# A change to a kernel

A Trainium2 kernel in raw Bass for eight cores. Each change is traced through the code before it is run; then its result is given, and at the end why.

## The inputs

From the reference program:

~~~python
D_MODEL = 2048
BATCH = 2
SEQ = 8192
DEPTH = 1
CHUNK = 64
D_MIX = D_MODEL
CONV_WIDTH = D_MIX // 2
CONV_HEADS = 8
CONV_HEAD_DIM = CONV_WIDTH // CONV_HEADS
CONV_K = 3
POOL_WIDTH = D_MIX - CONV_WIDTH
POOL_WINDOWS = (2, 4, 8, 16)
N_POOL_GROUPS = len(POOL_WINDOWS)
POOL_GROUP_DIM = POOL_WIDTH // N_POOL_GROUPS
IN_PROJ_WIDTH = 3 * CONV_WIDTH + POOL_WIDTH
D_FF = ((8 * D_MODEL // 3 + 255) // 256) * 256
EPS = 1e-6
kernel_name = "hybrid_shortconv_multiscale_pool_block"
def setup_inputs(seed: int = 0) -> dict:
    key = jax.random.key(seed)
    ks = jax.random.split(key, 16)
    L = DEPTH
    def nrm(k, shape, fan_in):
        return jax.random.normal(k, shape, jnp.float32) * (fan_in ** -0.5)
    def gain(k, shape):
        return 1.0 + 0.05 * jax.random.normal(k, shape, jnp.float32)
    return {
        "x": jax.random.normal(ks[0], (BATCH, SEQ, D_MODEL), jnp.float32),
        "ln_mix_pre": gain(ks[1], (L, D_MODEL)),
        "w_in": nrm(ks[2], (L, D_MODEL, IN_PROJ_WIDTH), D_MODEL),
        "conv_w": nrm(ks[3], (L, CONV_K, CONV_WIDTH), CONV_K),
        "pool_w": nrm(ks[4], (L, N_POOL_GROUPS, POOL_GROUP_DIM, POOL_GROUP_DIM), POOL_GROUP_DIM),
        "pool_scale": gain(ks[5], (L, POOL_WIDTH)),
        "w_out": nrm(ks[6], (L, D_MIX, D_MODEL), D_MIX),
        "ln_mix_post": gain(ks[7], (L, D_MODEL)),
        "ln_ffn_pre": gain(ks[8], (L, D_MODEL)),
        "w_gate": nrm(ks[9], (L, D_MODEL, D_FF), D_MODEL),
        "w_up": nrm(ks[10], (L, D_MODEL, D_FF), D_MODEL),
        "w_down": nrm(ks[11], (L, D_FF, D_MODEL), D_FF),
        "ln_ffn_post": gain(ks[12], (L, D_MODEL)),
    }
~~~

## The kernel

This version passes the check below. Parts that the changes do not touch are left out, as marked.

~~~python
import numpy as np
import concourse.bass as bass
import concourse.mybir as mybir
from concourse.bass_utils import run_bass_kernel_spmd
from contextlib import ExitStack
F32 = mybir.dt.float32
BF16 = mybir.dt.bfloat16
AF = mybir.ActivationFunctionType
ALU = mybir.AluOpType
N_CORES = 8
D = 2048
KC = 16
TT = 512
# ... lines 14 to 17 left out
FC = 44
# ... lines 19 to 24 left out
        self.sem, self.n, self.value = sem, 0, {}
    def tick(self, *events):
        self.n += 1
        for ev in events:
            self.value[ev] = self.n
        return 1
# ... lines 31 to 35 left out
    def at(self, *event):
        return self.value[event] if PASS["real"] else 1
# ... lines 38 to 41 left out
    def then_inc(self, sem, n):
        return self
class Queue:
    def __init__(self, engine):
        self.engine, self.past = engine, {}
    def wait_ge(self, sem, value):
        if self.engine is None or self.past.get(sem.name, 0) >= value:
            return
        self.past[sem.name] = value
        self.engine.wait_ge(sem, value)
    def matmul(self, out, **kw):
        return self.engine.matmul(out, **kw) if self.engine is not None else Nothing()
# ... lines 54 to 67 left out
        self.slots, self.turn, self.of, self.before, self.holder = list(slots), 0, {}, {}, {}
# ... lines 69 to 82 left out
        self.holder[s] = key
        return s
    def give(self, *key):
        self.kept.discard(self.of[key])
    def restart(self):
        self.turn, self.holder, self.kept = 0, {}, set()
def std_plan():
    plan, ns, nx, ng = {}, 0, 0, 0
    for m in range(1, 8 * STD_P + 1):
        st, x1, xg, closed = [], [], [], False
# ... lines 93 to 105 left out
        plan[m] = (st, closed, x1, xg)
    assert ns == KC
# ... lines 108 to 118 stand in the diff
    return ("std", p, par if f == 0 else 0, f, z)
def unit_stages():
    stages = []
    for p in range(2):
        for j in range(8):
            stages += [("in", p, j, 0), ("in", p, j, 1)]
        for h in range(2):
            stages += [("out", p, h, i) for i in range(8)]
        stages += [("std", p, 0, f, z) for f in range(STD_P) for z in range(2)]
        stages += [("std", p, 1, 0, z) for z in range(2)]
        for n in range(NG):
            stages.append(("gu", p, n))
# ... lines 131 to 151 stand in the diff
    xt = nc.dram_tensor("xt", [NTILE, 128, KC, TT], F32, kind="ExternalInput").ap()
    xhalo_d = nc.dram_tensor("xhalo_d", [128, KC, HALO], F32, kind="ExternalInput").ap()
    consts_d = nc.dram_tensor("consts", [128, NCONST], F32, kind="ExternalInput").ap()
    w_in_d = nc.dram_tensor("wst_in", [16, 128, 4096], F32, kind="ExternalInput").ap()
# ... lines 156 to 164 left out
    with ExitStack() as es:
        def sb(name, shape, dt):
            return es.enter_context(nc.sbuf_tensor(name, shape, dt))
        def count(name):
            return Count(es.enter_context(nc.semaphore(name)))
        XG = sb("XG", [128, 56, TT], BF16)
        F0 = sb("F0", [128, FC, TT], BF16)
        F1 = sb("F1", [128, FC, TT], BF16)
        units = [sb(f"unit{i}", [128, 4096], BF16) for i in range(5)]
        Tt = [sb(f"tt{i}", [128, TT], F32) for i in range(10)]
# ... lines 175 to 183 left out
        mm, ac, dv = count("mm_done"), count("act_done"), count("vec_done")
# ... lines 185 to 188 left out
        y_out = [count(f"y_out{i}") for i in range(8)]
# ... lines 190 to 197 left out
        block = es.enter_context(nc.Block())
        bank_ring, sq_ring, sc_ring = Ring(range(8)), Ring(range(4)), Ring((4, 5))
        gt_ring = Ring((0, 1, 2, 3, 4, 5, 6, 9))
        rings = [bank_ring, sq_ring, sc_ring, gt_ring]
        def ps(*key):
            return banks[bank_ring.of[key]]
# ... lines 204 to 214 left out
        def xg(par, k):
            return XG[:, 16 * par + k, :]
# ... lines 217 to 244 left out
        def mov(i):
            return f32v(F1[:, 2 * i:2 * i + 2, :])
# ... lines 247 to 253 left out
        def unit(st):
            return units[SLOT[st]]
        def unit_at(st):
            return unit_in[SLOT[st]]
        def quad(st, n):
            return unit(st)[:, 1024 * n:1024 * n + 1024]
        def SQ(z, n):
# ... lines 261 to 266 stand in the diff
        def tensor_program(q):
            def bank(*key, keep=False):
                b = bank_ring.take(*key, keep=keep)
                old = bank_ring.before[key]
                if old is not None and ac.has("bank", *old):
                    q.wait_ge(ac.sem, ac.at("bank", *old))
                if old is not None and dv.has("bank", *old):
                    q.wait_ge(dv.sem, dv.at("bank", *old))
                return banks[b]
            def unit_ready(st):
                q.wait_ge(unit_at(st).sem, unit_at(st).at(*st))
            def ones_mm(out, rhs, first, end):
                return q.matmul(out, lhsT=ones[:], rhs=rhs, start=first, stop=end)
            def first_norm(t):
                b = bank("x_stat", t, keep=True)
                for kc in range(KC):
                    src = ac if kc % 2 == 0 else dv
                    q.wait_ge(src.sem, src.at("x_sq", t, kc))
                    ones_mm(b[:], sqv("x_sq", t, kc), kc == 0, kc == KC - 1).then_inc(
                        mm.sem, mm.tick(("x_stat", t, kc), ("sq", "x_sq", t, kc)))
                bank_ring.give("x_stat", t)
            def in_stage(p):
                def cols(s):
                    j = SEQ[s][1]
# ... lines 291 to 299 stand in the diff
                        for k in range(KC):
                            i = q.matmul(b[:, 16 * hi:16 * hi + HALO], lhsT=wv(st, k, col), rhs=xgh[:, k, :],
                                         start=k == 0, stop=k == KC - 1)
                    i.then_inc(mm.sem, mm.tick(("halo", s)))
                def M(s, part):
                    par, j = SEQ[s]
                    if p == 0 and s == 0:
                        if part == 1:
                            return
                        bs = {c[0]: bank("in", p, s, c[0]) for c in cols(s)}
                        for two in (cols(s)[:2], cols(s)[2:]):
                            unit_ready(two[0][1])
                            for k in range(KC):
                                q.wait_ge(dv.sem, dv.at("xg", p, par, k))
# ... lines 314 to 317 left out
                    else:
                        for name, st, col in cols(s)[2 * part:2 * part + 2]:
                            b = bank("in", p, s, name)
                            unit_ready(st)
                            for k in range(KC):
                                q.wait_ge(dv.sem, dv.at("xg", p, par, k))
                                i = q.matmul(b[:], lhsT=wv(st, k, col), rhs=xg(par, k), start=k == 0, stop=k == KC - 1)
# ... lines 325 to 341 stand in the diff
                        acc_stats("rs3", 0, 1)
                    M(s, 1)
            def head_stats(p, s):
                par, j = SEQ[s]
                b = bank("hst", p, s)
                q.wait_ge(ac.sem, ac.at("y_sq", p, s))
                ones_mm(b[:], sqv("y_sq", p, s), True, True).then_inc(mm.sem, mm.tick(("hst", p, s), ("sq", "y_sq", p, s)))
                if j % 2 == 1:
                    g = j // 2
                    for e2 in range(2):
                        b = bank("yp", p, s, e2)
                        q.wait_ge(dv.sem, dv.at("pl", p, par, j))
                        q.wait_ge(poolw_in.sem, poolw_in.at("poolw", p))
                        for k in range(2):
                            i = q.matmul(b[:], lhsT=poolw[:, g, k, e2 * 128:(e2 + 1) * 128], rhs=PL(4 * par + (2 * g + k) % 4),
                                         start=k == 0, stop=k == 1)
                        i.then_inc(mm.sem, mm.tick(("yp", p, s, e2)))
            def pool_stats(p, s):
                if SEQ[s][1] % 2 != 1:
                    return
                b = bank("pst", p, s)
                for e2 in range(2):
                    q.wait_ge(ac.sem, ac.at("yp_sq", p, s, e2))
                    ones_mm(b[:], sqv("yp_sq", p, s, e2), e2 == 0, e2 == 1).then_inc(
                        mm.sem, mm.tick(("pst", p, s, e2), ("sq", "yp_sq", p, s, e2)))
            def acc_stats(what, p, par):
                b = bank(what, p, par)
                q.wait_ge(dv.sem, dv.at("acc_out", what, p, par))
                ones_mm(b[:], sqv("acc_out", what, p, par), True, True).then_inc(
                    mm.sem, mm.tick((what, p, par), ("sq", "acc_out", what, p, par)))
            def chain_stat(p, par, i):
                b = bank("cst", p, par, keep=True) if i == 0 else ps("cst", p, par)
                q.wait_ge(ac.sem, ac.at("x1_sq", p, par, i))
                ones_mm(b[:], csq(i), i == 0, i == KC - 1).then_inc(mm.sem, mm.tick(("cst", p, par, i)))
# ... lines 376 to 394 stand in the diff
                        acc_stats("rs1", p, 0)
# ... lines 396 to 398 left out
            def std_tile(p, par):
                m = 0
                for f in STD_F[par]:
                    for e2 in range(2):
                        for z in range(2):
# ... lines 404 to 406 left out
                            for h in range(2):
# ... lines 408 to 411 left out
                                if h == 1:
                                    i.then_inc(mm.sem, mm.tick(("std", p, par, f, e2, z), ("unit", *st)))
                                if par == 0:
                                    m += 1
                                    if m == 2:
# ... lines 417 to 427 stand in the diff
                    if n < NG:
# ... lines 429 to 456 stand in the diff
                        q.wait_ge(ac.sem, ac.at("nx_sq", t, kc))
                        ones_mm(b[:], sqv("nx_sq", t, kc), kc == 0, kc == KC - 1).then_inc(
                            mm.sem, mm.tick(("nx_stat", t, kc), ("sq", "nx_sq", t, kc)))
                        if kc == KC - 1:
                            bank_ring.give("nx_stat", t)
            def dn_tile(p, par):
                for c in range(8):
                    bs = [bank("dn", p, par, 2 * c), bank("dn", p, par, 2 * c + 1)]
                    for ch in range(3):
# ... lines 466 to 469 left out
                        for e2 in range(2):
# ... lines 471 to 474 left out
                            done = [("dn", p, par, 2 * c + e2)] if ch == 2 else [("dn_part", p, par, c, ch, e2)]
# ... lines 476 to 497 left out
        def scalar_program(q):
            def act(func, out, in_, *done, scale=1.0, bias=0.0):
                if func == AF.Copy:
                    return q.activation(out=out, in_=in_, func=func).then_inc(ac.sem, ac.tick(*done))
                return q.activation(out=out, in_=in_, func=func, scale=scale, bias=bias).then_inc(ac.sem, ac.tick(*done))
            def rsqrt(bank_key, n, out, *done):
                cols = out.shape[1]
                act(AF.Ln, out, ps(*bank_key)[:, 0:cols], ("bank", *bank_key), scale=1.0 / n, bias=EPS)
# ... lines 506 to 536 left out
            def heads(p, s):
                par, j = SEQ[s]
                out = sc_take("head", p, s)
                q.wait_ge(mm.sem, mm.at("hst", p, s))
                rsqrt(("hst", p, s), 128, out[:], ("head", p, s))
# ... lines 542 to 549 stand in the diff
            def pools(p, s):
                if SEQ[s][1] % 2 != 1:
                    return
                out = sc_take("pool", p, s)
                q.wait_ge(mm.sem, mm.at("pst", p, s, 1))
                rsqrt(("pst", p, s), 256, out[:], ("pool_rs", p, s))
            def in_stage(p):
                def E0(s):
# ... lines 558 to 567 stand in the diff
                            q.wait_ge(dv.sem, dv.at("pp", p, s - 1))
                        act(AF.Copy, small[:, 0:2], ps("halo", s)[:, 14:16], ("haloC", s))
                    else:
                        if s >= 1:
# ... lines 572 to 575 left out
                        q.wait_ge(dv.sem, dv.at("cu", p, s))
# ... lines 577 to 579 left out
                def E1(s):
# ... lines 581 to 584 left out
                    if s >= 1:
                        q.wait_ge(dv.sem, dv.at("pl", p, *SEQ[s - 1]))
                    act(AF.Copy, vb[:, 16:16 + TT], ps("in", p, s, "v")[:], ("v", p, s), ("bank", "in", p, s, "v"))
                    out = sq_take("y_sq", p, s)
                    q.wait_ge(dv.sem, dv.at("y", p, s))
                    act(AF.Square, out, mov(2 + s % 2), ("y_sq", p, s))
                    if t == 0:
                        act(AF.Copy, vb[:, 0:16], ps("halo", s)[:, 32:48], ("v0", p, s), ("bank", "halo", s))
                    else:
                        q.wait_ge(ac.sem, ac.at("carry_v", t - 1, j))
                        act(AF.Copy, vb[:, 0:16], carry_v[:, j, :], ("v0", p, s))
                    if t < NTILE - 1:
                        q.wait_ge(ac.sem, ac.at("v0", p, s))
                        act(AF.Copy, carry_v[:, j, :], vb[:, TT:TT + 16], ("carry_v", t, j))
                if p == 1:
                    q.wait_ge(dv.sem, dv.at("xg", 1, 1, KC - 1))
                for s in range(16):
                    if p == 0 and s == 1:
                        first_norm(1)
# ... lines 604 to 613 stand in the diff
                rsqrt((what, p, par), D, out[:], (what, p, par))
# ... lines 615 to 634 left out
                    q.wait_ge(mm.sem, mm.at("yp", p, 15, 1))
# ... lines 636 to 645 left out
            def chain_rsqrt(p, par):
                q.wait_ge(mm.sem, mm.at("cst", p, par, KC - 1))
                rsqrt(("cst", p, par), D, Tt[1][:], ("rs2", p, par))
# ... lines 649 to 656 stand in the diff
                        acc_rsqrt("rs1", p, 0, Tt[0])
# ... lines 658 to 665 left out
            def std_tile(p, par):
                def silu(n):
                    f, e2 = HALVES[par][n]
# ... lines 669 to 673 left out
                    q.wait_ge(mm.sem, mm.at("std", p, par, f, e2, 0))
                    act(AF.Silu, Tt[(4, 9)[n % 2]][:], ps("std", p, par, f, e2, 0)[:], ("silu", p, par, n),
                        ("bank", "std", p, par, f, e2, 0))
# ... lines 677 to 702 left out
                        q.wait_ge(mm.sem, mm.at("P1", p, n))
                        act(AF.Copy, out[:], ps("a", p, n)[:], ("s1", p, n))
                        out = gt_take("s5", p, n)
                        q.wait_ge(mm.sem, mm.at("P5", p, n))
                        act(AF.Copy, out[:], ps("b", p, n)[:], ("s5", p, n))
                    if n >= 1:
                        q.wait_ge(mm.sem, mm.at("P4", p, n - 1))
# ... lines 710 to 713 left out
                    q.wait_ge(mm.sem, mm.at("P6", p, n))
# ... lines 715 to 748 left out
            q.wait_ge(halo_in.sem, halo_in.at("halo"))
# ... lines 750 to 764 left out
        def vector_program(q):
            def tt(out, in0, in1, op, *done):
                return q.tensor_tensor(out=out, in0=in0, in1=in1, op=op).then_inc(dv.sem, dv.tick(*done))
# ... lines 768 to 770 left out
            def own():
                q.wait_ge(dv.sem, dv.n)
# ... lines 773 to 788 left out
            def pools(p, s):
                par, j = SEQ[s]
                if j % 2 != 1:
                    return
                q.wait_ge(ac.sem, ac.at("pool_rs", p, s))
                for e2 in range(2):
                    c = j - 1 + e2
                    if p == 1 and par == 1 and c < 8:
                        q.wait_ge(y_out[c // 4].sem, y_out[c // 4].at("y", 0, 1, c // 4))
                    stt(mixed(par, 8 + c), mov(4 + e2), cst(C_PSC + c), sc("pool", p, s)[:], ALU.mult,
                        ("mixed", p, par, 8 + c), ("pool", p, s, e2), ("sc", "pool", p, s))
            def in_stage(p):
                cu, vb, sA, sB, pp = wide(0), wide(1), wide(2), wide(3), mov(1)
# ... lines 802 to 814 stand in the diff
                    own()
                    q.tensor_scalar(out=pp, in0=cu[:, 2:2 + TT], scalar1=cst(C_CONV + 16 + j), scalar2=None, op0=ALU.mult).then_inc(
                        dv.sem, dv.tick(("pp0", p, s)))
# ... lines 818 to 823 left out
                def E1(s):
# ... lines 825 to 846 left out
                    if g >= 3:
# ... lines 848 to 855 stand in the diff
                    if t == 0:
                        own()
# ... lines 858 to 876 stand in the diff
                key = (what, p, par, i)
# ... lines 878 to 882 left out
                else:
                    out = ("acc_out", {"out": "rs1", "dn": "rs3"}[what], p, par)
                    old = sq_ring.before.get(out)
# ... lines 886 to 901 left out
            def chain_xf(p, par, i):
# ... lines 903 to 908 left out
                stt(xg(par, i), xs(i, par), cst(C_G2 + i), Tt[1][:], ALU.mult, ("xf", p, par, i))
# ... lines 910 to 917 stand in the diff
                        chain_start(p, 0)
# ... lines 919 to 927 left out
            def std_tile(p, par):
                def gated(n):
                    f, e2 = HALVES[par][n]
                    q.wait_ge(mm.sem, mm.at("std", p, par, f, e2, 1))
                    q.wait_ge(ac.sem, ac.at("silu", p, par, n))
                    tt(ffa(par, 2 * f + e2), ps("std", p, par, f, e2, 1)[:], Tt[(4, 9)[n % 2]][:], ALU.mult,
                       ("ff", p, par, 2 * f + e2), ("std_end", p, par), ("bank", "std", p, par, f, e2, 1))
# ... lines 935 to 961 left out
                def sums_a(n):
                    st, z = ("gu", p, n), n % 2
                    q.wait_ge(unit_at(st).sem, unit_at(st).at(*st))
                    if n >= 2:
                        q.wait_ge(mm.sem, mm.at("P6", p, n - 2))
                    tt(SQ(z, 0), quad(st, 2), quad(st, 3), ALU.add, ("S1", p, n))
                    own()
                    tt(SQ(z, 1), SQ(z, 0), quad(st, 0), ALU.subtract, ("S2", p, n))
                    tt(quad(st, 2), quad(st, 0), quad(st, 2), ALU.subtract, ("S3", p, n))
                def sums_b(n):
                    st = ("gu", p, n)
                    q.wait_ge(mm.sem, mm.at("P1", p, n))
# ... lines 974 to 980 left out
                q.wait_ge(mm.sem, mm.at("unit", *BEFORE_SUMS[p]))
# ... lines 982 to 984 left out
                q.wait_ge(mm.sem, mm.at("std", p, 1, *HALVES[1][-1], 1))
# ... lines 986 to 990 left out
                        q.wait_ge(mm.sem, mm.at("P7", p, n - 1))
# ... lines 992 to 1003 left out
                        q.wait_ge(mm.sem, mm.at("P4", p, n - 1))
# ... lines 1005 to 1009 left out
                    q.wait_ge(mm.sem, mm.at("P2", p, n))
# ... lines 1011 to 1014 left out
                    q.wait_ge(mm.sem, mm.at("P3", p, n))
# ... lines 1016 to 1021 left out
            def tail_scale(p, par, i):
                q.wait_ge(ac.sem, ac.at("e", "dn", p, par, i))
                stt(ffv(par, i), ffv(par, i), cst(C_G3 + i), Tt[3][:], ALU.mult, ("fs", p, par, i))
# ... lines 1025 to 1034 left out
                    q.wait_ge(mm.sem, mm.at("P4", p, NG - 1))
# ... lines 1036 to 1073 left out
        def gpsimd_program(q):
            state = {"load": 0, "conv": 0}
# ... lines 1076 to 1082 stand in the diff
                    q.wait_ge(mm.sem, mm.at("unit", *old))
                if st[0] == "in":
# ... lines 1085 to 1124 left out
                    q.wait_ge(mm.sem, mm.at("dn", 0, 0, KC - 1))
# ... lines 1126 to 1128 left out
            def conv_dn(u):
                c, i = divmod(u, 4)
                convert(wd_bf[c][:, i * 2816:(i + 1) * 2816].rearrange("p (a b) -> p a b", b=1408),
                        w_dn_d[c][:, i * 2816:(i + 1) * 2816].rearrange("p (a b) -> p a b", b=1408), "wd", c, i)
            def add_y(p, par, n):
                q.wait_ge(x1_out[par][n].sem, x1_out[par][n].at("x1", p, par, n))
                q.wait_ge(dv.sem, dv.at("fs", p, par, 2 * n + 1))
                q.dma_start(out=yT[2 * p + par][:, 2 * n:2 * n + 2, :], in_=ffv2(par, n), accum_op=ALU.add).then_inc(
                    y_out[n].sem, y_out[n].landed(("y", p, par, n)))
            gone = set()
            done()
            load_pw(0)
            for p in range(2):
# ... lines 1142 to 1148 stand in the diff
                        conv_out(CONV_OUT_AT.index(s))
# ... lines 1150 to 1157 stand in the diff
                for n in range(NG):
                    if n >= 1:
                        done(("gu", p, n - 1))
# ... lines 1161 to 1174 stand in the diff
                        if p == 0 and h == 1 and c == 3:
# ... lines 1176 to 1178 left out
        def sync_program(q):
            def load_x(t, n, where, *ev):
                c = x_in[where][n]
                q.dma_start(out=xs2(n, where), in_=xt[t][:, 2 * n:2 * n + 2, :]).then_inc(c.sem, c.landed(ev))
# ... lines 1183 to 1196 left out
            q.dma_start(out=xhalo[:], in_=xhalo_d).then_inc(halo_in.sem, halo_in.landed(("halo",)))
            for n in range(8):
                load_x(0, n, 0, "x", 0, n)
            for n in range(8):
                q.wait_ge(dv.sem, dv.at("xg", 0, 0, 2 * n + 1))
# ... lines 1202 to 1216 stand in the diff
                for n in range(4, 8):
# ... lines 1218 to 1242 left out
                            q.wait_ge(dv.sem, dv.at("xg", 1, 0, n - 2))
                        load_chunk(2, n, (6, 9)[n % 2], "op", 0, n)
                if p == 1:
                    q.wait_ge(mm.sem, mm.at("P4", 1, NG - 1))
# ... lines 1247 to 1252 left out
                        q.wait_ge(dv.sem, dv.at("xg", 1, 1, n - 4) if n >= 4 else dv.at("xg", 1, 0, KC - 1))
# ... lines 1254 to 1290 left out
def _host_layout(x, ln_mix_pre, w_in, conv_w, pool_w, pool_scale, w_out, ln_mix_post,
# ... lines 1292 to 1295 left out
    w_in_p = w_in.reshape(D, 4, 8, 128)[:, [1, 2, 3, 0]].transpose(0, 2, 1, 3).reshape(D, 4096)
# ... lines 1297 to 1299 left out
        np.stack([wg, wu], axis=0).transpose(4, 0, 3, 5, 1, 2, 6).reshape(44, 128, 4096))
    def stage_major(w, ncol):
# ... lines 1302 to 1308 stand in the diff
        wd.reshape(44, 128, 8, 256).transpose(2, 1, 0, 3).reshape(8, 128, 44 * 256))
# ... lines 1310 to 1351 left out
~~~

## The check

Each version is built for the chip and then run in the instruction-level simulator with its race detector on. The run must end, and the outputs must be finite and agree with the reference within bounds. A version can fail by a data race, a semaphore race, a deadlock, NaN or inf, wrong values, a read of memory that it has not written, or a refusal by the build. The simulator fills memory that was never written with NaN and refuses most reads of bytes that still belong to an earlier tile.

## Change 1, to the kernel above

~~~diff
--- before.py
+++ after.py
@@ -108,11 +108,15 @@
     return plan, list(range(ng, KC))
 STD_PLAN, STD_REST = std_plan()
 N_ACC = 3
-SEQ = [(par, j + dj) for j in range(0, 8, 2) for par in (0, 1) for dj in (0, 1)]
+J0 = 2
+SEQ = [(par, j) for par in (0, 1) for j in range(J0)] + [(par, j) for j in range(J0, 8) for par in (0, 1)]
+TAIL_PAIRS = [6, 7, 0, 1, 2, 3, 4, 5]
+STEP = {pj: s for s, pj in enumerate(SEQ)}
+POOLED = [s for s in range(16) if SEQ[s][1] % 2 == 1]
 GROUPS = [(kind, f) for f in range(STD_P, 22) for kind in ("g", "u")]
 NG = len(GROUPS)
 CONV_OUT_AT = [3, 4, 5, 7, 8, 9, 11, 12]
-N_CONV_GU = 22
+N_CONV_GU = 24
 STD_F = [list(range(STD_P)), list(range(STD_P - 1, -1, -1))]
 HALVES = [[(f, e2) for f in STD_F[par] for e2 in range(2)] for par in range(2)]
 def std_unit(p, par, f, z):
@@ -131,21 +135,25 @@
         for h in range(2):
             for c in range(8):
                 stages += [("dn", p, h, c, ch) for ch in range(3)]
-    slot, before, before_sums, turn, holder = {}, {}, [], [0, 1, 2, 3, 4], {}
+    slot, before, before_sums, before_isums, turn, holder = {}, {}, [], [], [0, 1, 2, 3, 4], {}
     for st in stages:
-        s = next(x for x in turn if x < 4 or st[0] not in ("std", "gu"))
+        s = next(x for x in turn if x < 4 or st[0] not in ("in", "std", "gu"))
         if st[0] == "std" and st[2] == 1:
             s = slot[("std", st[1], 0, STD_P - 1, st[4])]
         slot[st], before[st] = s, holder.get(s)
         holder[s] = st
+        if st[0] == "in":
+            if holder.get(4) != ("isums", st[1]):
+                before_isums.append(holder.get(4))
+            holder[4] = ("isums", st[1])
         if st[0] in ("std", "gu"):
             if holder[4][0] != "sums":
                 before_sums.append(holder[4])
             holder[4] = ("sums", st[1])
         turn.remove(s)
         turn.append(s)
-    return stages, slot, before, before_sums
-STAGES, SLOT, BEFORE, BEFORE_SUMS = unit_stages()
+    return stages, slot, before, before_sums, before_isums
+STAGES, SLOT, BEFORE, BEFORE_SUMS, BEFORE_ISUMS = unit_stages()
 PLACE = {st: n for n, st in enumerate(STAGES)}
 def build_program():
     nc = bass.Bass("TRN2", target_bir_lowering=False)
@@ -261,6 +269,12 @@
             return units[4][:, (2 * z + n) * 1024:(2 * z + n + 1) * 1024]
         def XB(lo):
             return XG[:, lo:lo + 8, :]
+        IT1, IT2, IT3 = F0[:, 36:44, :], F1[:, 20:28, :], F0[:, 28:36, :]
+        def IT4(lo, hi):
+            if hi <= 4:
+                return F1[:, 28 + lo:28 + hi, :]
+            t = Tt[lo // 2 - 2][:].bitcast(BF16).rearrange("p (k n) -> p k n", n=TT)
+            return t[:, lo % 2:lo % 2 + hi - lo, :]
         def csq(i):
             t = Tt[(3, 6)[(i // 2) % 2]][:].bitcast(BF16)
             return t[:, (i % 2) * TT:(i % 2 + 1) * TT]
@@ -291,9 +305,10 @@
                     u0, u1 = ("in", p, j, 0), ("in", p, j, 1)
                     return (("C", u0, 0), ("u", u0, 1), ("v", u1, 0), ("B", u1, 1))
                 def wv(st, k, col):
-                    return unit(st)[:, :].rearrange("p (k n) -> p k n", n=256)[:, k, col * 128:(col + 1) * 128]
-                def halos(s):
-                    b = bank("halo", s)
+                    o = (2 * col + k // 8) * 1024 + (k % 8) * 128
+                    return unit(st)[:, o:o + 128]
+                def halos(s, keep=False):
+                    b = bank("halo", s, keep=keep)
                     q.wait_ge(dv.sem, dv.at("xgh"))
                     for hi, (name, st, col) in enumerate(cols(s)[:3]):
                         unit_ready(st)
@@ -325,17 +340,69 @@
                             done = [("in", p, s, name)]
                             if par == 1 and name == "B":
                                 done += [("unit", "in", p, j, 0), ("unit", "in", p, j, 1)]
-                            if s in (14, 15) and name == "B":
-                                done.append(("in_done", p, par))
                             i.then_inc(mm.sem, mm.tick(*done))
                     if p == 0 and par == 0 and part == 0:
                         halos(s)
-                for s in range(16):
-                    M(s, 0)
+                def stats(s):
+                    if s >= 2:
+                        pool_stats(p, s - 2)
                     if s >= 1:
                         head_stats(p, s - 1)
-                    if s >= 2:
-                        pool_stats(p, s - 2)
+                def plain(s, col):
+                    par, j = SEQ[s]
+                    name, st, c = cols(s)[col]
+                    b = bank("in", p, s, name)
+                    unit_ready(st)
+                    for k in range(KC):
+                        i = q.matmul(b[:], lhsT=wv(st, k, c), rhs=xg(par, k), start=k == 0, stop=k == KC - 1)
+                    done = [("in", p, s, name)]
+                    if par == 1 and name == "B":
+                        done.append(("unit", "in", p, j, 1))
+                        if j == 7:
+                            done.append(("in_done", p, 1))
+                    i.then_inc(mm.sem, mm.tick(*done))
+                def seven(s):
+                    j = SEQ[s][1]
+                    st, z = ("in", p, j, 0), j % 2
+                    unit_ready(st)
+                    if p == 0:
+                        halos(s, keep=True)
+                    a = bank("ia", p, j, keep=True)
+                    product(a, quad(st, 0), xgk(0), True, ("iP1", p, j))
+                    b = bank("ib", p, j)
+                    q.wait_ge(dv.sem, dv.at("iS1", p, j))
+                    q.wait_ge(dv.sem, dv.at("iT", p))
+                    product(b, SQ(z, 0), lambda k: IT1[:, k, :], True, ("iP5", p, j))
+                    q.wait_ge(ac.sem, ac.at("is1", p, j))
+                    q.wait_ge(dv.sem, dv.at("iS2", p, j))
+                    product(a, SQ(z, 1), lambda k: IT2[:, k, :], False, ("iP6", p, j))
+                    c = bank("ic", p, j)
+                    product(c, quad(st, 1), xgk(8), True, ("iP2", p, j))
+                    q.wait_ge(ac.sem, ac.at("is5", p, j))
+                    q.wait_ge(dv.sem, dv.at("iS4", p, j))
+                    product(b, quad(st, 0), xgk(24), False, ("iP3", p, j))
+                    q.wait_ge(ac.sem, ac.at("ih2", p, j))
+                    q.wait_ge(dv.sem, dv.at("iT3", p))
+                    product(a, quad(st, 2), lambda k: IT3[:, k, :], False, ("iP7", p, j))
+                    stats(s)
+                    plain(s, 2)
+                    q.wait_ge(dv.sem, dv.at("ic22", p, j))
+                    product(a, quad(st, 3), lambda k: IT4(k, k + 1)[:, 0, :], False, ("in", p, s, "u"), ("unit", "in", p, j, 0))
+                    bank_ring.give("ia", p, j)
+                    plain(s, 3)
+                    if p == 0:
+                        bank_ring.give("halo", s)
+                for s in range(16):
+                    if SEQ[s][1] >= J0:
+                        if SEQ[s][0] == 0:
+                            seven(s)
+                        else:
+                            plain(s, 2)
+                            stats(s)
+                            plain(s, 3)
+                        continue
+                    M(s, 0)
+                    stats(s)
                     if p == 0 and s == 1:
                         first_norm(1)
                     if p == 1 and s == 0:
@@ -376,19 +443,27 @@
                 if i == KC - 1:
                     bank_ring.give("cst", p, par)
             def out_tile(p, par):
-                for i in range(KC):
+                def block(i, lo, hi):
                     st = ("out", p, par, i // 2)
-                    b = bank("out", p, par, i)
+                    b = bank("out", p, par, i) if lo == 0 else ps("out", p, par, i)
                     unit_ready(st)
                     w = unit(st)[:, :].rearrange("p (k n) -> p k n", n=256)
-                    for k in range(KC):
+                    for k in range(lo, hi):
                         q.wait_ge(dv.sem, dv.at("mixed", p, par, k))
                         inst = q.matmul(b[:], lhsT=w[:, k, (i % 2) * 128:(i % 2 + 1) * 128], rhs=mixed(par, k),
                                         start=k == 0, stop=k == KC - 1)
-                    inst.then_inc(mm.sem, mm.tick(("out", p, par, i), ("unit", *st)))
-                    if par == 0 and i == 0:
-                        head_stats(p, 15)
-                        pool_stats(p, 14)
+                    if hi == KC:
+                        inst.then_inc(mm.sem, mm.tick(("out", p, par, i), ("unit", *st)))
+                if par == 0:
+                    pool_stats(p, 14)
+                    block(0, 0, KC - 2)
+                    block(1, 0, KC - 2)
+                    head_stats(p, 15)
+                    block(0, KC - 2, KC)
+                    block(1, KC - 2, KC)
+                for i in range(KC):
+                    if par == 1 or i >= 2:
+                        block(i, 0, KC)
                     if par == 0 and i == 2:
                         pool_stats(p, 15)
                     if par == 1 and i == 0:
@@ -417,11 +492,13 @@
                                         acc_stats("rs1", p, 1)
                                     for x in STD_PLAN[m][0]:
                                         chain_stat(p, 1, x)
-            def product(b, lhs, lo, first, *done):
+            def product(b, lhs, rhs, first, *done):
                 for k in range(8):
-                    i = q.matmul(b[:], lhsT=lhs[:, k * 128:(k + 1) * 128], rhs=XG[:, lo + k, :],
+                    i = q.matmul(b[:], lhsT=lhs[:, k * 128:(k + 1) * 128], rhs=rhs(k),
                                  start=first and k == 0, stop=k == 7, skip_group_check=not first)
                 i.then_inc(mm.sem, mm.tick(*done))
+            def xgk(lo):
+                return lambda k: XG[:, lo + k, :]
             def gu_fast(p):
                 for n in range(NG + 1):
                     st, z = ("gu", p, n), n % 2
@@ -429,28 +506,28 @@
                         a = bank("a", p, n)
                         unit_ready(st)
                         q.wait_ge(dv.sem, dv.at("xf", p, 1, KC - 1))
-                        product(a, quad(st, 0), 0, True, ("P1", p, n))
+                        product(a, quad(st, 0), xgk(0), True, ("P1", p, n))
                         b = bank("b", p, n)
                         q.wait_ge(dv.sem, dv.at("S1", p, n))
                         q.wait_ge(dv.sem, dv.at("T", p))
-                        product(b, SQ(z, 0), 32, True, ("P5", p, n))
+                        product(b, SQ(z, 0), xgk(32), True, ("P5", p, n))
                     if n >= 1:
                         q.wait_ge(dv.sem, dv.at("c22", p, n - 1))
-                        product(ps("a", p, n - 1), quad(("gu", p, n - 1), 3), 48, False, ("P4", p, n - 1), ("unit", "gu", p, n - 1))
+                        product(ps("a", p, n - 1), quad(("gu", p, n - 1), 3), xgk(48), False, ("P4", p, n - 1), ("unit", "gu", p, n - 1))
                     if n == NG:
                         return
                     q.wait_ge(ac.sem, ac.at("s1", p, n))
                     q.wait_ge(dv.sem, dv.at("S2", p, n))
-                    product(a, SQ(z, 1), 40, False, ("P6", p, n))
+                    product(a, SQ(z, 1), xgk(40), False, ("P6", p, n))
                     c = bank("c", p, n)
-                    product(c, quad(st, 1), 8, True, ("P2", p, n))
+                    product(c, quad(st, 1), xgk(8), True, ("P2", p, n))
                     q.wait_ge(ac.sem, ac.at("s5", p, n))
                     q.wait_ge(dv.sem, dv.at("S4", p, n))
-                    product(b, quad(st, 0), 24, False, ("P3", p, n))
+                    product(b, quad(st, 0), xgk(24), False, ("P3", p, n))
                     q.wait_ge(ac.sem, ac.at("h2", p, n))
                     q.wait_ge(dv.sem, dv.at("S3", p, n))
                     q.wait_ge(dv.sem, dv.at("T3", p))
-                    product(a, quad(st, 2), 16, False, ("P7", p, n))
+                    product(a, quad(st, 2), xgk(16), False, ("P7", p, n))
                     if p == 0 and 2 <= n < 34:
                         t, kc = divmod(n - 2, KC)
                         b = bank("nx_stat", t, keep=True) if kc == 0 else ps("nx_stat", t)
@@ -542,8 +619,8 @@
                 if j % 2 == 1:
                     for e2 in range(2):
                         q.wait_ge(mm.sem, mm.at("yp", p, s, e2))
-                        if s > 1:
-                            q.wait_ge(dv.sem, dv.at("pool", p, s - 2, e2))
+                        if s > POOLED[0]:
+                            q.wait_ge(dv.sem, dv.at("pool", p, POOLED[POOLED.index(s) - 1], e2))
                         act(AF.Copy, mov(4 + e2), ps("yp", p, s, e2)[:], ("yp", p, s, e2))
                         out = sq_take("yp_sq", p, s, e2)
                         act(AF.Square, out, ps("yp", p, s, e2)[:], ("yp_sq", p, s, e2), ("bank", "yp", p, s, e2))
@@ -558,10 +635,19 @@
                     par, j = SEQ[s]
                     t = 2 * p + par
                     cu = wide(0)
-                    q.wait_ge(mm.sem, mm.at("in", p, s, "C"))
-                    if s >= 1:
+                    if j < J0:
+                        q.wait_ge(mm.sem, mm.at("in", p, s, "C"))
+                        if s >= 1:
+                            q.wait_ge(dv.sem, dv.at("cu", p, s - 1))
+                        act(AF.Copy, mov(0), ps("in", p, s, "C")[:], ("C", p, s), ("bank", "in", p, s, "C"))
+                    elif par == 0:
+                        q.wait_ge(mm.sem, mm.at("iP1", p, j))
                         q.wait_ge(dv.sem, dv.at("cu", p, s - 1))
-                    act(AF.Copy, mov(0), ps("in", p, s, "C")[:], ("C", p, s), ("bank", "in", p, s, "C"))
+                        act(AF.Copy, mov(0), ps("ia", p, j)[:], ("is1", p, j))
+                        q.wait_ge(mm.sem, mm.at("iP5", p, j))
+                        act(AF.Copy, Tt[9][:], ps("ib", p, j)[:], ("is5", p, j))
+                        q.wait_ge(mm.sem, mm.at("iP6", p, j))
+                        act(AF.Copy, Tt[6][:], ps("ia", p, j)[:], ("ih2", p, j))
                     if t == 0:
                         q.wait_ge(mm.sem, mm.at("halo", s))
                         if s >= 1:
@@ -604,10 +690,10 @@
                     if p == 1 and s == 0:
                         acc_rsqrt("rs3", 0, 1, Tt[3])
                     E0(s)
+                    if s >= 2:
+                        pools(p, s - 2)
                     if s >= 1:
                         heads(p, s - 1)
-                    if s >= 2:
-                        pools(p, s - 2)
                     E1(s)
             def acc_rsqrt(what, p, par, out):
                 q.wait_ge(mm.sem, mm.at(what, p, par))
@@ -649,8 +735,8 @@
             def out_tile(p, par):
                 for i in range(KC):
                     if par == 0 and i == 0:
+                        pools(p, 14)
                         heads(p, 15)
-                        pools(p, 14)
                     if par == 0 and i == 2:
                         pools(p, 15)
                     if par == 1 and i == 0:
@@ -802,13 +888,23 @@
                 def E0(s):
                     par, j = SEQ[s]
                     t = 2 * p + par
-                    q.wait_ge(ac.sem, ac.at("C", p, s))
-                    q.wait_ge(mm.sem, mm.at("in", p, s, "u"))
+                    if j < J0:
+                        q.wait_ge(ac.sem, ac.at("C", p, s))
+                        C, u = mov(0), ps("in", p, s, "u")
+                    elif par == 0:
+                        q.wait_ge(dv.sem, dv.at("ic11", p, j))
+                        C, u = mov(0), ps("ia", p, j)
+                    else:
+                        q.wait_ge(dv.sem, dv.at("ic22", p, j))
+                        C, u = Tt[6], Tt[9]
+                    if j < J0 or par == 0:
+                        q.wait_ge(mm.sem, mm.at("in", p, s, "u"))
                     if s >= 1 and 2 * p + SEQ[s - 1][0] < NTILE - 1:
                         q.wait_ge(ac.sem, ac.at("carry_cu", 2 * p + SEQ[s - 1][0], SEQ[s - 1][1]))
                     if s >= 1:
                         q.wait_ge(dv.sem, dv.at("pp", p, s - 1))
-                    tt(cu[:, 2:2 + TT], mov(0), ps("in", p, s, "u")[:], ALU.mult, ("cu", p, s), ("bank", "in", p, s, "u"))
+                    held = ("bank", "in", p, s, "u") if j < J0 else ("bank", "ia", p, j) if par == 0 else ("cu", p, s)
+                    tt(cu[:, 2:2 + TT], C[:, :], u[:, :], ALU.mult, ("cu", p, s), held)
                     if t == 0:
                         q.wait_ge(ac.sem, ac.at("haloC", s))
                         tt(cu[:, 0:2], small[:, 0:2], ps("halo", s)[:, 30:32], ALU.mult, ("cu0", p, s), ("bank", "halo", s))
@@ -848,8 +944,8 @@
                         own()
                         tt(sB[:, 15:528], sA[:, 15:528], sA[:, 7:520], ALU.add)
                         cur = sB
-                    if s >= 8:
-                        q.wait_ge(mm.sem, mm.at("yp", p, s - 8 if s % 2 else s - 7, 1))
+                    if j >= 4:
+                        q.wait_ge(mm.sem, mm.at("yp", p, STEP[(par, (j - 4) | 1)], 1))
                     own()
                     pl = PL(4 * par + j % 4)
                     stt(pl, cur[:, 16:16 + TT], 1.0 / (2 << g), vb[:, 16:16 + TT], ALU.subtract, ("pl", p, par, j))
@@ -858,19 +954,69 @@
                         tt(small[:, 16:32], cur[:, 16:32], consts[:, C_INV + g * 16:C_INV + (g + 1) * 16], ALU.mult)
                         own()
                         tt(pl[:, 0:16], small[:, 16:32], vb[:, 16:32], ALU.subtract, ("pl", p, par, j))
+                def sums_a(j):
+                    st, z = ("in", p, j, 0), j % 2
+                    q.wait_ge(unit_at(st).sem, unit_at(st).at(*st))
+                    if j >= J0 + 2:
+                        q.wait_ge(mm.sem, mm.at("iP6", p, j - 2))
+                    tt(SQ(z, 0), quad(st, 2), quad(st, 3), ALU.add, ("iS1", p, j))
+                    own()
+                    tt(SQ(z, 1), SQ(z, 0), quad(st, 0), ALU.subtract, ("iS2", p, j))
+                def fold(j):
+                    st, z = ("in", p, j, 0), j % 2
+                    q.wait_ge(mm.sem, mm.at("iP1", p, j))
+                    q.wait_ge(dv.sem, dv.at("iS2", p, j))
+                    tt(quad(st, 2), quad(st, 0), quad(st, 2), ALU.subtract, ("iS3", p, j))
+                    own()
+                    tt(quad(st, 0), quad(st, 1), SQ(z, 1), ALU.subtract, ("iS4", p, j))
+                    if j == J0:
+                        if p == 1:
+                            for n in (6, 7):
+                                q.wait_ge(y_out[n].sem, y_out[n].at("y", 0, 1, n))
+                        tt(IT3, XB(24), XB(16), ALU.subtract, ("iT3", p))
+                    q.wait_ge(mm.sem, mm.at("iP2", p, j))
+                    q.wait_ge(ac.sem, ac.at("is1", p, j))
+                    tt(mov(0), ps("ic", p, j)[:], mov(0), ALU.add, ("ic11", p, j), ("bank", "ic", p, j))
+                    q.wait_ge(mm.sem, mm.at("iP3", p, j))
+                    q.wait_ge(ac.sem, ac.at("ih2", p, j))
+                    tt(Tt[6][:], ps("ib", p, j)[:], Tt[6][:], ALU.add, ("ic12", p, j), ("bank", "ib", p, j))
+                    q.wait_ge(mm.sem, mm.at("iP7", p, j))
+                    q.wait_ge(ac.sem, ac.at("is5", p, j))
+                    tt(Tt[9][:], ps("ia", p, j)[:], Tt[9][:], ALU.add, ("ic22", p, j))
+                def operand_sums(s):
+                    if s == J0:
+                        q.wait_ge(dv.sem, dv.at("xg", p, 1, KC - 1))
+                        if p == 1:
+                            q.wait_ge(mm.sem, mm.at("dn", 0, 1, KC - 1))
+                        tt(IT1, XB(16), XB(0), ALU.subtract)
+                        own()
+                        tt(IT2, XB(24), IT1, ALU.subtract)
+                    if s == J0 + 1:
+                        own()
+                        tt(IT4(0, 4), XG[:, 8:12, :], IT2[:, 0:4, :], ALU.subtract)
+                        tt(IT4(4, 6), XG[:, 12:14, :], IT2[:, 4:6, :], ALU.subtract)
+                        tt(IT4(6, 8), XG[:, 14:16, :], IT2[:, 6:8, :], ALU.subtract, ("iT", p))
+                if BEFORE_ISUMS[p] is not None:
+                    q.wait_ge(mm.sem, mm.at("unit", *BEFORE_ISUMS[p]))
                 for s in range(16):
+                    par, j = SEQ[s]
                     if p == 0 and s == 1:
                         first_norm(1)
+                    operand_sums(s)
+                    if j >= J0 and par == 0:
+                        fold(j)
+                    if s >= 2 * J0 - 1 and par == 1 and j < 7:
+                        sums_a(j + 1)
                     E0(s)
+                    if s >= 2:
+                        pools(p, s - 2)
                     if s >= 1:
                         heads(p, s - 1)
-                    if s >= 2:
-                        pools(p, s - 2)
                     E1(s)
                     if p == 1 and s < 8:
                         tail_start(0, 1)
-                        tail_scale(0, 1, 2 * s)
-                        tail_scale(0, 1, 2 * s + 1)
+                        tail_scale(0, 1, 2 * TAIL_PAIRS[s])
+                        tail_scale(0, 1, 2 * TAIL_PAIRS[s] + 1)
             def acc_add(what, p, par, i):
                 if i == 0:
                     return
@@ -910,8 +1056,8 @@
             def out_tile(p, par):
                 for i in range(KC):
                     if par == 0 and i == 0:
+                        pools(p, 14)
                         heads(p, 15)
-                        pools(p, 14)
                     if par == 0 and i == 2:
                         pools(p, 15)
                     if par == 1 and i == 0:
@@ -1076,7 +1222,10 @@
             def load(st):
                 size, s = 4096, SLOT[st]
                 old = BEFORE[st]
-                if old is not None and old[0] == "sums":
+                if old is not None and old[0] == "isums":
+                    q.wait_ge(mm.sem, mm.at("iP6", old[1], 7))
+                    q.wait_ge(dv.sem, dv.at("iS4", old[1], 7))
+                elif old is not None and old[0] == "sums":
                     q.wait_ge(mm.sem, mm.at("P6", old[1], NG - 1))
                     q.wait_ge(dv.sem, dv.at("S4", old[1], NG - 1))
                 elif old is not None:
@@ -1142,7 +1291,9 @@
                 for s in range(16):
                     par, j = SEQ[s]
                     if p == 1 and 1 <= s < 9:
-                        add_y(0, 1, s - 1)
+                        add_y(0, 1, TAIL_PAIRS[s - 1])
+                    if s == 15:
+                        gone.add(("isums", p))
                     if par == 1:
                         done(("in", p, j, 0), ("in", p, j, 1))
                     if p == 0 and s in CONV_OUT_AT:
@@ -1150,8 +1301,8 @@
                 for h in range(2):
                     for i in range(8):
                         done(("out", p, h, i))
-                        if p == 0 and i % 3 == 0:
-                            conv_dn(3 * h + i // 3)
+                        if p == 0 and h == 0 and i % 2 == 0:
+                            conv_dn(i // 2)
                 done(std_unit(p, 0, 0, 0), std_unit(p, 0, 0, 1))
                 for f in STD_F[1]:
                     done(std_unit(p, 1, f, 0), std_unit(p, 1, f, 1))
@@ -1161,14 +1312,14 @@
                     if n == NG - 1:
                         gone.add(("sums", p))
                     if p == 0 and n * N_CONV_GU // NG != (n + 1) * N_CONV_GU // NG:
-                        conv_dn(6 + n * N_CONV_GU // NG)
+                        conv_dn(4 + n * N_CONV_GU // NG)
                 done(("gu", p, NG - 1))
                 for h in range(2):
                     for c in range(8):
                         for ch in range(3):
                             done(("dn", p, h, c, ch))
                             if p == 0 and h == 0 and c < 4 and ch == 0:
-                                conv_dn(6 + N_CONV_GU + c)
+                                conv_dn(4 + N_CONV_GU + c)
                         if h == 1 and c < 4:
                             add_y(p, 0, 2 * c)
                             add_y(p, 0, 2 * c + 1)
@@ -1202,15 +1353,16 @@
                 load_x(1, n, 0, "x", 1, n)
             for p in range(2):
                 if p == 0:
-                    for n in range(8):
+                    for n in range(4):
                         q.wait_ge(dv.sem, dv.at("xg", 0, 1, 2 * n + 1))
                         load_x(0, n, 0, "x", 0, n, "r")
                 else:
-                    for n in range(8):
-                        if n < 6:
-                            q.wait_ge(y_out[n + 2].sem, y_out[n + 2].at("y", 0, 1, n + 2))
+                    for n in range(4):
+                        q.wait_ge(y_out[n + 2].sem, y_out[n + 2].at("y", 0, 1, n + 2))
                         load_x(2, n, 0, "x", 2, n, "r")
                 q.wait_ge(mm.sem, mm.at("in_done", p, 1))
+                for n in range(4, 8):
+                    load_x(2 * p, n, 0, "x", 2 * p, n, "r")
                 for n in range(4):
                     load_x(2 * p + 1, n, 1, "x", 2 * p + 1, n, "r")
                 q.wait_ge(mm.sem, mm.at("out", p, 0, KC - 1))
@@ -1302,7 +1454,8 @@
         K, N = w.shape
         return np.ascontiguousarray(
             w.reshape(K // 128, 128, N // ncol, ncol).transpose(2, 1, 0, 3).reshape(N // ncol, 128, (K // 128) * ncol))
-    wst_in = stage_major(w_in_p, 256)
+    wst_in = np.ascontiguousarray(
+        w_in_p.reshape(2, 8, 128, 16, 2, 128).transpose(3, 2, 4, 0, 1, 5).reshape(16, 128, 4096))
     wst_out = stage_major(np.asarray(w_out, f32)[0], 256)
     wd = np.asarray(w_down, f32)[0]
     wst_dn = np.ascontiguousarray(
~~~

### Trace

1. Hunks in order.
 - `SEQ` becomes (0,0),(0,1),(1,0),(1,1), then (0,j),(1,j) for j=2..7. `TAIL_PAIRS`, `STEP` and `POOLED` are new; `N_CONV_GU` becomes 24.
 - `unit_stages` keeps "in" off slot 4 and returns `BEFORE_ISUMS`.
 - IT1..IT4 are laid in F0, F1, Tt[0] and Tt[1].
 - Tensor queue: `wv` layout, `plain`, `seven`, split out blocks, `product` taking a callable.
 - Scalar: copies is1, is5, ih2; pools before heads.
 - Vector: `sums_a`, `fold`, `operand_sums`, a new E0, PL wait, tail order.
 - Gpsimd: isums wait, `add_y` order, `conv_dn` counts.
 - Sync: x reload split 4+4. Host: `wst_in` layout.

2. Weight layout. `wv` reads at `(2 * col + k // 8) * 1024 + (k % 8) * 128`. The host reshape is (khalf, k8, partition, unit, col, 128), and the transpose (3,2,4,0,1,5) gives unit, partition, col, khalf, k8, 128. The offsets match, so quads 0..3 are A11, A12, A21, A22. XG blocks 0, 8, 16, 24 are B11, B21, B12, B22.

3. Algebra. iS1=A21+A22, iS2=S1-A11, iS3=A11-A21, iS4=A12-S2; IT1=B12-B11, IT2=B22-IT1, IT3=B22-B12, IT4=B21-IT2. Bank ia goes P1, +P6 (U2, copied as ih2), +P7, then +A22·IT4, which is u of par 0. ic11=P2+P1 is C of par 0. ic12=(P5+P3)+U2 is C of par 1. ic22=U3+P5 is u of par 1. E0 takes mov(0) with ia for par 0, and Tt[6] with Tt[9] for par 1. Correct.

4. Does the in-place weight change spoil another reader? `fold` writes quad 2 and quad 0 after `iP1`. Halos read all four quads of u0, but stand before P1 on the tensor queue; the skill page on TensorE states that matmuls complete in program order. The par 1 pass uses only columns 2 and 3, in u1. P3 waits iS4; P7 follows it, and iS3 precedes iS4 on the vector queue. The u0 release comes with the last product. Closed.

5. When do the operand sums run? `if s == J0` means s=2 and the IT4 part s=3, while the first `seven` is s=4. At s=2 the vector queue waits `("xg", p, 1, KC - 1)`; `iT` is ticked at s=3. Between IT1, IT2 and IT4 stands `own()`. IT4's indices: k=0..3 in F1[28:32], k=4,5 in Tt[0], k=6,7 in Tt[1], two 512-column bf16 chunks each, as the writes do. Every operand has its producer.

6. Slot 4. The "in" stages cycle over slots 0..3, two per j, so two j are held. At p=0 `BEFORE_ISUMS` is None. Slot 4 stays at the front of `turn`, so ("out",p,0,0) takes it with before=("isums",p). Its load waits iP6 and iS4 of j=7, the last readers of `SQ`. `gone.add(("isums", p))` is at s=15 before `done`. At p=1 the vector queue waits the unit tick of the dn stage that held it. `sums_a(j)` from j=4 waits iP6 of j-2; P5 precedes P6. Closed.

7. Loads against sums_a: s=3 needs unit (2,0), whose slot is freed by step 2's B tick; s=5 needs j=3, freed at step 3; s=7 needs j=4, freed by `seven` of j=2 and u1's B at step 5. The gpsimd queue asks at s=2, 3, 5. No cycle.

8. PSUM handshakes. ia: P1, is1, P6 (waits is1), ih2, P7 (waits ih2), ic22, P4 (waits ic22), E0. ib: P5, is5, P3 (waits is5), ic12. ic: P2, ic11. No engine pair overlaps on a bank. Each addition has one PSUM input and one SBUF input. Bank events: ia at E0, ib at ic12, ic at ic11. Halo is kept for p=0: ACT's haloC precedes DVE's cu0 by a wait, and v0 follows y.

9. Ring deadlock? Widest step, s=8: halo and ia kept, then ib, ic, pst(6), hst(7), yp(7)×2 fill six others; v and B reuse ib and ic, freed by ic12 and ic11 in `fold(8)`. Those two do not need v. The first four banks come from holders that iteration s-1 frees: pst(s-3), hst(s-2), yp(s-2), v(s-1), B(s-1). No wait runs forward.

10. Pools before heads. ACT `heads(7)` in iteration 8 waits pool(6), produced by vector `pools(6)`, now earlier in the same iteration. On the tensor queue pool_stats(6) precedes head_stats(7). With the old order this would hang; all three queues are swapped. The tail too: pool_stats(14), then blocks 0 and 1 over k<14. pools(14) writes mixed 14 and 15, which only the later halves need. Two open groups sit in different banks; five ring takes do not wrap.

11. sq ring, four slots. Iteration 8: yp_sq(7,0) replaces y_sq(6), freed at step 7; yp_sq(7,1) and y_sq(8) replace yp_sq(6,·), freed by pool_stats(6), which comes before the yp(7) products anyway. Closed.

12. Tt[6], Tt[9], mov(0) reuse: ACT waits cu(s-1), the par 1 reader of the previous j, before is1, so is5 and ih2 follow it. Tt[0] and Tt[1] next hold rs1 and rs2, written after mm waits later than the in stage.

13. F0 and the reloads. `xs2`, `ffv2` and `mixed` are left out. The old waits pair xs n with y n+2. IT3 at p=1 waits y 6 and 7. Sync now omits those waits for n=4,5: is that a race? `fold(2)` waits both y values, iT3 follows, P7 waits iT3, `in_done` follows P7. The order is transitive. Loads 4..7 coming after in_done protect IT1 and IT3. Whether F0[40:44] and F1[20:32] have another user in the in stage rests on left-out lines. At p=1 the wait on dn(0,1,KC-1) covers matmul reads.

14. Tail and y. Pair 6 is scaled at s=0 and added at gpsimd s=1; pair 7 at s=1 and 2; fold(2) at s=4 comes later. pools(3) at iteration 5 needs y 0: scaled at iteration 2, added at s=3. No cycle. y n=2..5 serve the first four reloads.

15. Remaining counts. `in_done` par 1 is ticked at j=7; the old s=14,15 were both par 1, so no par 0 name vanished. conv_dn: 4, then 4..27, then 28..31, giving 32. PL waits yp of `(j - 4) | 1` with the same par, the last reader of that chunk.

16. Weighing. No fault follows from the printed lines. The riskiest new access is the reload of x n=4,5 without its own y wait, closed by the y 6,7 waits in `fold` and `in_done`. What remains is an unseen user of the IT regions, and the rounding of seven bf16 products, which the gu stage already uses. The forecast is a pass.

Verdict before the run: it passes the check (chance of passing: 84 in 100).

### Result

The version passed the check. It also gave the right result on a Trainium2 chip.

## Why change 1 passed

A near version failed with a data race:

~~~text
PsumBankConflict: PSUM bank conflict (core 0): Activation READ(bank6) and the earlier PE WRITE(bank6) both use PSUM bank 6, partitions 0-31, and nothing orders them: the earlier instruction is PE instruction #144 and engine Activation is only synchronized with PE instructions through #128.
Prior Instruction I-1195 :  PE Matmult out=[dt.float32@bank6_set+32:[[512, 128], [1, 16]]] in=[dt.bfloat16@xgh_set+240:[[256, 128], [1, 16]], dt.bfloat16@unit1_set+1920:[[4096, 128], [1, 128]]] start_tensor_calc=False stop_tensor_calc=True tile_size=(128, 128) tile_position=(0, 0)  update:S[mm_done]++1
[cut]
~~~

From that version to this one (the hunks that bear on the fault; 8 others are left out):

~~~diff
--- before.py
+++ after.py
@@ -307,15 +308,13 @@
                     o = (2 * col + k // 8) * 1024 + (k % 8) * 128
                     return unit(st)[:, o:o + 128]
-                def halos(s, lo, hi_):
-                    b = bank("halo", s, keep=True) if lo == 0 else ps("halo", s)
+                def halos(s, keep=False):
+                    b = bank("halo", s, keep=keep)
                     q.wait_ge(dv.sem, dv.at("xgh"))
-                    for hi, (name, st, col) in list(enumerate(cols(s)))[lo:hi_]:
+                    for hi, (name, st, col) in enumerate(cols(s)[:3]):
                         unit_ready(st)
                         for k in range(KC):
                             i = q.matmul(b[:, 16 * hi:16 * hi + HALO], lhsT=wv(st, k, col), rhs=xgh[:, k, :],
                                          start=k == 0, stop=k == KC - 1)
-                    i.then_inc(mm.sem, mm.tick(("halo", s, hi_)))
-                    if hi_ == 3:
-                        bank_ring.give("halo", s)
+                    i.then_inc(mm.sem, mm.tick(("halo", s)))
                 def M(s, part):
                     par, j = SEQ[s]
@@ -344,6 +343,5 @@
                             i.then_inc(mm.sem, mm.tick(*done))
                     if p == 0 and par == 0 and part == 0:
-                        halos(s, 0, 2)
-                        halos(s, 2, 3)
+                        halos(s)
                 def stats(s):
                     if s >= 2:
@@ -369,5 +367,5 @@
                     unit_ready(st)
                     if p == 0:
-                        halos(s, 0, 2)
+                        halos(s, keep=True)
                     a = bank("ia", p, j, keep=True)
                     product(a, quad(st, 0), xgk(0), True, ("iP1", p, j))
@@ -386,13 +384,13 @@
                     q.wait_ge(ac.sem, ac.at("ih2", p, j))
                     q.wait_ge(dv.sem, dv.at("iT3", p))
-                    product(a, quad(st, 2), xgk(16), False, ("iP7", p, j))
+                    product(a, quad(st, 2), lambda k: IT3[:, k, :], False, ("iP7", p, j))
                     stats(s)
                     plain(s, 2)
-                    if p == 0:
-                        halos(s, 2, 3)
                     q.wait_ge(dv.sem, dv.at("ic22", p, j))
                     product(a, quad(st, 3), lambda k: IT4(k, k + 1)[:, 0, :], False, ("in", p, s, "u"), ("unit", "in", p, j, 0))
                     bank_ring.give("ia", p, j)
                     plain(s, 3)
+                    if p == 0:
+                        bank_ring.give("halo", s)
                 for s in range(16):
                     if SEQ[s][1] >= J0:
@@ -644,5 +650,5 @@
                         act(AF.Copy, Tt[6][:], ps("ia", p, j)[:], ("ih2", p, j))
                     if t == 0:
-                        q.wait_ge(mm.sem, mm.at("halo", s, 2))
+                        q.wait_ge(mm.sem, mm.at("halo", s))
                         if s >= 1:
                             q.wait_ge(dv.sem, dv.at("pp", p, s - 1))
@@ -670,5 +676,4 @@
                     act(AF.Square, out, mov(2 + s % 2), ("y_sq", p, s))
                     if t == 0:
-                        q.wait_ge(mm.sem, mm.at("halo", s, 3))
                         act(AF.Copy, vb[:, 0:16], ps("halo", s)[:, 32:48], ("v0", p, s), ("bank", "halo", s))
                     else:
~~~

The place that the near version broke is the halo bank. One bank holds three 16-column results: ACT reads columns 14:16 for `haloC`, DVE reads 30:32, and ACT reads 32:48. `halos` writes all three in one run of matmuls and ticks `("halo", s)` once, after the last. ACT's `mm.at("halo", s)` therefore puts the first read after every PE write. In `seven` the bank is kept until `bank_ring.give("halo", s)`, after `plain(s, 3)`.

The near version split this into `halos(s, 0, 2)` and `halos(s, 2, 3)`, and ACT's first read, the `haloC` copy, waited only for `mm.at("halo", s, 2)`; its later `v0` copy did wait for `mm.at("halo", s, 3)`. The message names a PE write to bank6 at column 32, last k step, with weights at unit1 offset 1920. That is 1024 + 7·128, the last k block of column 0 of the second unit: the `v` halo. PE #144 against #128 leaves exactly 16 matmuls uncovered, one column's `KC` steps. The reader's line was cut, but the printed waits leave only the `haloC` copy: ACT's other read of that bank waits for the third column's tick.

Its columns differ from those written. The skill page on PSUM says disjoint columns of one bank and quadrant still collide and must be guarded by bank × quadrant. The Strassen-style products hold because each reuse of ia and ib waits for the read before it (`is1`, `ih2` and `ic22` for ia, `is5` for ib). The simulator and the chip both passed this version.

The trace in hindsight. The forecast was right, but no step tested the wait the near version broke. Step 8 comes closest, ordering ACT and DVE on the halo bank without checking that ACT waits for all three PE writes. Its "Halo is kept for p=0" is false at s=0 and s=1: there `halos(s)` leaves keep=False.

Step 9's "`fold(8)`" should be fold(4): s=8 is (0,4). Its "pst(s-3)" does not exist at s=8, since SEQ[5] is (1,2) and `pool_stats` returns for even j. The list of holders is off as well: if the ring goes round in turn (its `take` is left out), the last eight takes before s=8 put hst(5), v(6), B(6) and v(7) in the first four banks.

Steps 10, 13 and 14 recount correctly, including the y 6,7 chain. Steps 6 and 13 rested partly on left-out lines; the result settles the open F0/F1 doubt for this run.

To carry over. When results for several readers share one PSUM bank, check that the first reader's wait covers the last matmul into that bank and quadrant, not only the columns it reads, or that each later matmul into them waits for that read, as with ia and ib.
